# A change to a kernel

A Trainium2 kernel in raw Bass. Each change is traced through the code before it is run; then its result is given, and at the end why.

## The inputs

From the reference program:

~~~python
D_MODEL = 1024
BATCH = 1
SEQ = 256
DEPTH = 2
A_HEADS = 4
A_KEY_DIM = 128
A_VAL_DIM = 128
A_KEY_WIDTH = A_HEADS * A_KEY_DIM
A_WIDTH = A_HEADS * A_VAL_DIM
HGRN_CHUNK = 64
B_WIDTH = D_MODEL - A_WIDTH
B_BLOCKS = 8
B_BLOCK_DIM = B_WIDTH // B_BLOCKS
B_CONV = 4
RG_C = 8.0
C_HEADS = 16
C_HEAD_DIM = D_MODEL // C_HEADS
Q_BLOCK = 128
D_FF = 2816
FFN_CONV = 3
EPS = 1e-6
N_EVEN = (DEPTH + 1) // 2
N_ODD = DEPTH // 2
EVEN_SIZES = (A_KEY_WIDTH, A_KEY_WIDTH, A_WIDTH, A_WIDTH, B_WIDTH, B_WIDTH)
EVEN_IN = sum(EVEN_SIZES)
ODD_SIZES = (D_MODEL, D_MODEL, D_MODEL, C_HEADS)
ODD_IN = sum(ODD_SIZES)
N_MIXERS = 2
N_EVEN_2 = (DEPTH + 1) // 2
N_ODD_2 = DEPTH // 2
MLA_HEADS = 16
QK_NOPE = 64
QK_ROPE = 32
V_DIM = 64
Q_LORA = 384
KV_LORA = 256
MLA_IN = Q_LORA + KV_LORA + QK_ROPE
ROPE_THETA = 10000.0
NEG_INF = -1e30
S5_GROUP = 16
S5_GROUPS = D_MODEL // S5_GROUP
S5_STATE = 64
DT_MIN = 0.001
DT_MAX = 0.1
N_EXPERTS = 8
TOP_K = 2
D_FF_EXPERT = 3584
def setup_inputs(seed=0):
    out = dict(first_inputs(seed))
    for name, value in second_inputs(seed + 1).items():
        if name != "x":
            out[name + "_2"] = value
    return out
def setup_inputs(seed=0):
    import zlib
    import numpy as np
    out = dict(_drawn_inputs(seed))
    spreads = {}
    factors = {'hgrn_lb_logits': 4.924,
     'rg_ba': 8.0,
     'rg_bx': 8.0,
     'ffn_conv_b': 3.364,
     'mix_norm_2': 2.893,
     'mla_q_norm_2': 8.0,
     'mla_kv_norm_2': 5.224,
     's5_lambda_re_2': 64.0,
     's5_lambda_im_2': 26.824,
     's5_log_dt_2': 39.2,
     's5_b_re_2': 59.384,
     's5_b_im_2': 50.248,
     's5_c_re_2': 29.936,
     's5_c_im_2': 51.24,
     'ffn_norm_2': 3.825}
    for name, (base, spread) in spreads.items():
        noise = np.random.default_rng([zlib.crc32(name.encode()), seed]).standard_normal(out[name].shape)
        drawn = base * np.exp(spread * noise) if base else spread * noise
        out[name] = __import__('jax').numpy.asarray(drawn.astype(out[name].dtype))
    for name, factor in factors.items():
        out[name] = (out[name] * factor).astype(out[name].dtype)
    return out
~~~

## The kernel

This version passes the check below. Parts that the changes do not touch are left out, as marked.

~~~python
from contextlib import ExitStack
import numpy as np
import concourse.bass as bass
from concourse import mybir
P = 128
T = 256
D = 1024
KD = D // P
HEADS = 16
HD = D // HEADS
ROPE = 32
EPS = 1e-6
# ... lines 13 to 20 left out
EXPERTS = 8
# ... lines 22 to 26 left out
SLOTS = 4
SLOT = 6144
UNIT_TILES = 6
WORK = 4
# ... lines 31 to 36 stand in the diff
F32 = mybir.dt.float32
ALU = mybir.AluOpType
ACT = mybir.ActivationFunctionType
AX = mybir.AxisListType
TURN_A = 6.28125
TURN_B = float(np.float32(np.floor((2 * np.pi - TURN_A) * 2.0**21) / 2.0**21))
TURN_C = float(np.float32(2 * np.pi - TURN_A - TURN_B))
INV_TURN = float(np.float32(1 / (2 * np.pi)))
# ... lines 45 to 65 left out
UNIT0, LOADED, _n = {}, [], [0] * SLOTS
# ... lines 67 to 112 left out
CST = {}
# ... lines 114 to 118 left out
class Order:
    def __init__(self, eng, sem):
        self.eng, self.sem, self.n = eng, sem, 0
    def mark(self, instruction):
        instruction.then_inc(self.sem, 1)
        self.n += 1
        return self.n
    def wait(self, n=None):
        self.eng.wait_ge(self.sem, self.n if n is None else n)
def build_program(nc, a):
    ctx = ExitStack()
    with ctx:
# ... lines 131 to 134 left out
        slots = [sb(f"slot{i}", [P, SLOT]) for i in range(SLOTS)]
# ... lines 136 to 139 left out
        mixT = sb("mixT", [P, KD, T])
        proj = sb("proj", [P, 20, T])
        vtok = sb("vtok", [P, 2, D])
# ... lines 143 to 148 left out
        wr = sb("wr", [P, KD, EXPERTS])
# ... lines 150 to 153 left out
        tiny = sb("tiny", [P, 24, 8])
        idx = sb("idx", [P, 2, 8], mybir.dt.uint32)
# ... lines 156 to 161 stand in the diff
        chunk_mask = cst[:, CST["chunk"]:CST["chunk"] + T]
        time_row = cst[:, CST["time"]:CST["time"] + T]
        before = cst[:, CST["before"]:CST["before"] + P]
        pair_row = cst[:, CST["pair"]:CST["pair"] + PAIRS]
        iota8 = cst[:, CST["iota8"]:CST["iota8"] + 8]
        def v(name, i, n=1):
            return vec[:, VEC[name] + i:VEC[name] + i + n]
        def part(start, tiles=1):
            return scr[:, start * T:(start + tiles) * T]
        ps = ctx.enter_context(nc.psum_tensor("ps", [P, 8, 512], F32))
# ... lines 172 to 187 left out
        def tokens(n):
            return tok[:, n // 2, n % 2 * 512:n % 2 * 512 + 512]
# ... lines 190 to 193 left out
        small_loaded, late_loaded = sem("small_loaded"), sem("late_loaded")
# ... lines 195 to 198 left out
        slot_loaded = [sem(f"slot_loaded{i}") for i in range(SLOTS)]
        slot_free = sem("slot_free")
        cleared = sem("cleared")
# ... lines 202 to 223 left out
        hg = {n: sem("hg_" + n) for n in (
            "forget", "logf", "bcum", "decay", "exps", "gated", "turned", "taken", "scores",
            "scopied", "masked", "upd", "state", "out", "outtaken", "total",
            "root")}
        rg = {n: sem("rg_" + n) for n in (
# ... lines 229 to 238 stand in the diff
        out_taken = sem("out_taken")
        combined, first_copied = sem("combined"), sem("first_copied")
        moe_up_loaded = [sem(f"moe_up_loaded{i}") for i in range(RING)]
        moe_down_loaded = [sem(f"moe_down_loaded{i}") for i in range(RING)]
# ... lines 243 to 249 stand in the diff
        st = part(24, 6)
        vt = vtok[0:CHUNK].rearrange("p a (b n) -> p (a b) n", n=P)
        kt = yT[0:CHUNK].rearrange("p a (b n) -> p (a b) n", n=P)
        sc = proj[0:CHUNK, 4:8].rearrange("p a n -> p (a n)")
        xc = part(30, 4).rearrange("p (a n) -> p a n", a=4)
        rm = part(34, 4).rearrange("p (a n) -> p a n", a=4)
        ra, gr_, gi_ = proj[:, 8:12], mixT[:, 4:8], sq[:, 4:8]
        gbuf, vbuf, hid = ([part(4 * k + i) for i in range(4)] for k in range(3))
# ... lines 258 to 291 left out
        posf = scr[0:1, 24 * T:25 * T]
        onesrow = scr[0:1, 25 * T:25 * T + P]
# ... lines 294 to 300 left out
        tok = proj[:, 0:8].rearrange("p a n -> p (a n)").rearrange("p (g d) -> p g d", g=2)
        gain_row = yT[:, 0:4].rearrange("p a n -> p (a n)")
        xg = [part(i, 3).rearrange("p (a n) -> p a n", a=KD) for i in (12, 29)]
        ye = part(18, 4)[0:CAP]
        pick = part(22)[:, 0:2 * CAP].rearrange("p (g n) -> p g n", g=2)
        weighted = part(17)[:, 0:2 * CAP].rearrange("p (g n) -> p g n", g=2)
        place = part(23)[0:CAP]
        ysum = part(26, 3).rearrange("p (a n) -> p a n", a=KD)
        posm = part(24)[:, 0:2 * 8].rearrange("p (g n) -> p g n", g=2)
# ... lines 310 to 324 left out
        (LMAX, LD0, LD1, LD2, LSUM, LREC, LB, OML, SPA, SPE, SPL, SPM, SP4, SP8, LG0, LG1, MX0, MX1,
         IX0, IX1, CB0, CB1, GA, GB) = range(24)
        scale_of = {"fox": 1.0, "mla": float(np.float32((HD + ROPE) ** -0.5))}
        at0 = {"fox": 0, "mla": HEADS}
        mix_at = {"fox": KD, "mla": 2 * KD}
        mix0 = {"even_out": 0, "odd_out": KD, "mla_o": 2 * KD}
# ... lines 331 to 336 stand in the diff
            for g in range(2):
                sp.dma_start(xin[:, g], a["x"][g]).then_inc(x_loaded[g], 16)
# ... lines 339 to 342 left out
            sp.dma_start(slots[0][:, 0:first], a["w_even_in"][0, :, 0:first]).then_inc(first_loaded, 16)
            sp.dma_start(slots[0][:, first:], a["w_even_in"][0, :, first:]).then_inc(slot_loaded[0], 16)
            for name in STREAM:
                sizes, u0, w = phase_units(name), UNIT0[name], a["w_" + name]
                def load(u, unit, name=name, sizes=sizes, w=w, u0=u0):
                    sp.wait_ge(slot_free, unit + u0 + 1)
                    sp.dma_start(slots[(u0 + u) % SLOTS][:, 0:sizes[u]],
                                 w[bass.ds(unit, 1), :, 0:sizes[u]].rearrange("o p n -> p (o n)")
                                 ).then_inc(slot_loaded[(u0 + u) % SLOTS], 16)
# ... lines 352 to 356 left out
                for u in range(fours * SLOTS, len(sizes)):
# ... lines 358 to 364 left out
                    if name == "even_in" and u == 1:
                        for dst, small in ((rgw[:, :, :, :], "rgw"), (wf[:, :, :], "wf"),
                                           (wr[:, :, :], "wr"), (pos_i[:, :], "positions")):
                            sp.dma_start(dst, a[small]).then_inc(late_loaded, 16)
# ... lines 369 to 375 left out
            for h in range(RING):
                for s in ring_slots[0:1 if h < 3 else 2]:
                    sp.wait_ge(slot_free, SLOTS + max(n for n in range(len(LOADED))
# ... lines 379 to 397 left out
            for g in range(2):
                sp.wait_ge(out_taken, 2 * (g + 1))
                sp.dma_start(a["out"][g], proj[:, 0:8].rearrange("p a n -> p (a n)")[
                    :, g * D:(g + 1) * D]).then_inc(out_stored, 16)
            sp.wait_ge(out_stored, 32)
        @block.gpsimd
# ... lines 404 to 409 stand in the diff
                               ).then_inc(hg["masked"], 1)
            pool.wait_ge(mix_ready, KD)
# ... lines 412 to 417 stand in the diff
            def squares(name, src, ready, first, at_=0):
                for c in range(dict(NORMS)[name]):
                    act.wait_ge(ready, first + c + 1)
                    act.activation(sq[:, at_ + c], src[:, c], ACT.Square).then_inc(sq_ready, 1)
# ... lines 422 to 523 left out
            def attention(kind):
# ... lines 525 to 540 left out
                def turned(p):
# ... lines 542 to 683 left out
            def s5_mixer():
# ... lines 685 to 692 left out
                def sincos(q):
# ... lines 694 to 697 left out
                    own.wait()
                    act.activation(scs[q % 2], scs[q % 2], ACT.Sin, scale=-TWO_PI_SAFE,
                                   bias=float(np.pi / 2)).then_inc(s5["sincos"], 1)
# ... lines 701 to 709 left out
                for b in range(4):
                    act.wait_ge(s5["bturned"], b + 1)
                    act.activation(vtok[:, b // 2, (b % 2) * 512:(b % 2) * 512 + 512],
                                   ps[:, 4 + b, :], ACT.Copy).then_inc(s5["btaken"], 1)
                act.wait_ge(s5["kernel"], 1)
# ... lines 715 to 723 stand in the diff
                    act.activation(split(proj[:, q]), whole(ps[:, 2 + n % 2, 0:T]), ACT.Copy
                                   ).then_inc(tile_taken, 1)
                    sincos(q)
                for q in range(KD):
                    act.wait_ge(s5["ysum"], q + 1)
# ... lines 729 to 735 left out
            def take_tokens(half):
                act.wait_ge(mo["hturned"], half + 1)
                for g in range(2):
# ... lines 739 to 741 left out
                    if half == 0:
                        own.wait()
                        own.mark(act.activation(col[:, 26 + g:27 + g], col[:, 24 + g:25 + g], ACT.Copy,
                                                bias=EPS, scale=1.0 / D))
                    own.wait()
                if half:
                    for g in range(2):
                        act.activation(col[:, g:g + 1], col[:, 24 + g:25 + g], ACT.Sqrt,
                                       bias=col[:, 26 + g:27 + g], scale=1.0 / D).then_inc(rt["root"], 1)
                for g in range(2):
                    act.activation(vtok[:, g, half * 512:half * 512 + 512], ps[:, g, :], ACT.Copy
                                   ).then_inc(mo["htaken"], 1)
# ... lines 754 to 760 left out
            def experts():
                act.wait_ge(mo["flag"], 1)
                with act.If(act.value_load(crowded[0:1, 0:1], min_val=0, max_val=1) == 1):
                    for b in range(4):
                        act.wait_ge(rt["spread"], b + 1)
                        act.activation(mixT[:, 2 * b:2 * b + 2].rearrange("p a n -> p (a n)"),
                                       ps[:, b, :], ACT.Copy).then_inc(rt["taken"], 1)
                    for b in range(4):
                        act.wait_ge(rt["hturned"], b + 1)
                        for c in (2 * b, 2 * b + 1):
                            act.activation(hT[:, c], ps[:, 4 + b, c % 2 * T:c % 2 * T + T], ACT.Copy,
# ... lines 772 to 774 left out
                with act.Else():
                    experts_gathered()
                    act.activation(stat[:, 0, 0:1], ones[:, 0:1], ACT.Sqrt)
                    act.wait_ge(moe_free, RING + EXPERTS * FE_TILES)
# ... lines 779 to 784 stand in the diff
                act.activation(stat[:, 0, 0:1], ones[:, 0:1], ACT.Sqrt)
                take_tokens(1)
                for b in range(2):
                    act.wait_ge(fin["row"], b + 1)
                    act.activation(gain_row[:, b * 512:(b + 1) * 512], ps[:, 6 + b, :], ACT.Copy
                                   ).then_inc(fin["rowtaken"], 1)
                act.wait_ge(rt["diff"], 2)
                act.activation(tiny[:, GA:GA + 1, 0:2], tiny[:, GA:GA + 1, 0:2], ACT.Exp
                               ).then_inc(rt["exp"], 1)
            def final_norm():
                for g in range(2):
                    for half in range(2):
                        n = 2 * g + half
                        act.wait_ge(fin["tokens"], n + 1)
# ... lines 799 to 801 left out
                        own.wait()
# ... lines 803 to 805 left out
                    own.wait()
                    act.activation(col[:, 4 + g:5 + g], col[:, 25 + 2 * g:26 + 2 * g], ACT.Sqrt,
                                   bias=col[:, 28 + g:29 + g], scale=1.0 / D).then_inc(fin["root"], 1)
            act.wait_ge(cleared, 1)
            own.mark(act.activation(stat[:, 0, 0:1], ones[:, 0:1], ACT.Sqrt))
            for g in range(2):
# ... lines 812 to 814 left out
                own.wait()
                act.activation(col[:, g:g + 1], col[:, 24 + g:25 + g], ACT.Sqrt, bias=EPS,
                               scale=1.0 / D).then_inc(lead_act, 1)
# ... lines 818 to 822 left out
            own.wait()
            own.mark(act.activation(tiny[:, SPE, 0:4], tiny[:, SPA, 0:4], ACT.Exp, scale=-1.0))
            own.wait()
# ... lines 826 to 847 left out
        def _(pe):
# ... lines 849 to 1170 left out
            def values(phase, src, k, n0):
                units = len(phase_units(phase))
                for half in range(2):
# ... lines 1174 to 1182 left out
                    if units == 2 or half == 1:
                        pe.wait_ge(at["vtile"], n0 + 2 * half + 2)
                        pe.sem_inc(slot_free, 1)
            def fox():
# ... lines 1187 to 1194 left out
                for g in range(2):
                    pe.matmul(ps[:, 0, g:g + 1], rstd[0:1, g * P:(g + 1) * P], ones[0:1, 0:1],
                              start=True, stop=True, skip_group_check=True).then_inc(at["rcol"], 1)
                linear("odd_qk", hT, h_ready, H0["n4"], range(3, 16))
                pe.wait_ge(at["fscaled"], 1)
                pe.wait_ge(at["rcoltaken"], 1)
# ... lines 1201 to 1212 left out
            def mla():
                linear("mla_in", hT, h_ready, H0["m0"], range(2))
                presummed_total("m0")
# ... lines 1216 to 1224 stand in the diff
                linear("mla_uk", mnorm[:, 3:5], h_ready, H0["mkv"])
                pe.wait_ge(tile_taken, TILE0["mla_uk"] + 8)
                for i in range(5):
                    if i >= WORK:
                        pe.wait_ge(at["roped"], i - WORK + 1)
                    pe.matmul(work(i), rot, qpe_raw[:, i] if i < 4 else mraw[:, 5], start=True,
                              stop=True, skip_group_check=True).then_inc(at["turned"], 1)
                values("mla_uv", mnorm[:, 3:5], 2, 4)
                pe.wait_ge(at["roped"], 5)
# ... lines 1234 to 1246 left out
            def s5_mixer():
# ... lines 1248 to 1250 left out
                def inputs(q):
                    pe.wait_ge(tile_taken, TILE0["s5_in"] + q + 1)
                    if q:
                        pe.wait_ge(s5["rotated"], q)
# ... lines 1255 to 1262 left out
                    m.then_inc(s5["bu"], 1)
                def outputs(q):
                    if q >= 2:
                        pe.wait_ge(s5["ysum"], q - 1)
# ... lines 1267 to 1281 left out
                def glu(i, chunks):
                    n = TILE0["s5_glu"] + i
                    w = need("s5_glu", i // UNIT_TILES)
                    if chunks[0] == 0:
                        pe.wait_ge(tile_taken, n - 3 if i >= 6 else TILE0["s5_in"] + KD)
                        if i == 2:
                            pe.wait_ge(s5["rotated"], KD)
# ... lines 1289 to 1294 left out
                    if chunks[-1] == KD - 1:
                        m.then_inc(tile_ready, 1)
                        if i % UNIT_TILES == UNIT_TILES - 1 or i == 2 * KD - 1:
                            pe.wait_ge(tile_ready, n + 1)
                            pe.sem_inc(slot_free, 1)
                pe.wait_ge(s5["bbar"], 2)
                for n in range(16):
# ... lines 1302 to 1305 left out
                    if n % 4 == 3:
                        m.then_inc(s5["bturned"], 1)
# ... lines 1308 to 1315 left out
                m.then_inc(s5["kernel"], 1)
                pe.wait_ge(s5["astep"], 2)
                for n in range(16):
                    r, q = divmod(n, 8)
                    if n % 4 == 0:
                        pe.wait_ge(s5["btaken"], n // 4 + 1)
                    m = pe.transpose(ps[:, 4 + n // 4, (n % 4) * P:(n % 4 + 1) * P],
# ... lines 1323 to 1331 stand in the diff
                for q in range(KD):
                    if q + 1 < KD:
# ... lines 1334 to 1349 left out
            def turn_tokens(c):
                pe.wait_ge(x_ready, (X_VERSION["m3"] - 1) * KD + c + 1)
                if c == 4:
                    pe.wait_ge(mo["htaken"], 2)
# ... lines 1354 to 1362 left out
            def router():
                pe.wait_ge(tile_taken, TILE0["s5_glu"] + 2 * KD)
                for c in range(KD):
# ... lines 1366 to 1368 left out
                    if c % 4 == 3:
                        m.then_inc(fin["row"], 1)
# ... lines 1371 to 1381 left out
                return ups[f % RING]
            def down_weights(f, rounds):
# ... lines 1384 to 1389 stand in the diff
                        m = pe.matmul(acc(e)[:, g * P:(g + 1) * P],
                                      tiny[:, CB0 + g, e:e + 1].to_broadcast([P, P]), ident,
                                      start=True, stop=True, skip_group_check=True)
                    if e % 2:
                        m.then_inc(rt["spread"], 1)
# ... lines 1395 to 1428 left out
                pe.wait_ge(moe_free, RING + EXPERTS * FE_TILES)
                pe.sem_inc(acc_ready, KD)
# ... lines 1431 to 1436 left out
            def experts_gathered():
                def gather(e, bank0):
                    pe.wait_ge(mo["pick"], 2 * e + 2)
                    for b in range(2):
                        for k in range(4):
                            c = 4 * b + k
                            for g in range(2):
                                for s in range(0, P, STRIP):
                                    m = pe.matmul(ps[s:s + STRIP, bank0 + b, k * CAP:(k + 1) * CAP],
                                                  vtok[:, g, c * P + s:c * P + s + STRIP],
# ... lines 1447 to 1456 stand in the diff
                        m = pe.transpose(ps[0:CAP, 2 + d // 4, d % 4 * P:d % 4 * P + P], ysum[:, d],
                                         ident)
# ... lines 1459 to 1470 stand in the diff
                def up(e, f, i=0):
                    w = up_weights(f, i + e * (FE_TILES // RING))
                    for k in range(2):
                        for c in range(KD):
                            if f == k == 0:
                                pe.wait_ge(mo["xready"], e * KD + c + 1)
                            for s in range(0, P, STRIP):
# ... lines 1478 to 1482 left out
                def down(e, f, i=0):
                    w = down_weights(f, i + e * (FE_TILES // RING))
                    pe.wait_ge(hid_ready, i * RING + (e * FE_TILES + FT0["moe"] + f + 1))
                    if f == 0 and e:
                        pe.wait_ge(mo["yetaken"], 2 * e)
                    for d in range(KD):
                        for s in range(0, P, STRIP):
                            o = d * P + s
                            m = pe.matmul(y_sum(d)[s:s + STRIP], w[:, o:o + STRIP],
                                          hid[f % 4][:, 0:CAP], start=f == 0 and d % 5 == 0,
                                          stop=f == FE_TILES - 1, skip_group_check=True)
                    m.then_inc(moe_free, 1)
                gather(0, 2)
                up(0, 0)
                for e in range(EXPERTS):
                    for f in range(SINGLE):
# ... lines 1499 to 1516 stand in the diff
                            up(e, f + 1, i)
                            down(e, f, i)
                    if e + 1 < EXPERTS:
                        up(e + 1, 0)
                    down(e, FE_TILES - 1)
                turn_sums(EXPERTS - 1)
# ... lines 1523 to 1529 stand in the diff
                pe.wait_ge(mo["posm"], 2)
                pe.wait_ge(mo["htaken"], 4)
                pe.wait_ge(fin["rowtaken"], 2)
# ... lines 1533 to 1536 left out
            pe.sem_inc(slot_free, SLOTS)
            pe.wait_ge(cleared, 2)
# ... lines 1539 to 1573 left out
        def _(dve):
            own = Order(dve, dve_own)
            def step(instruction):
                own.mark(instruction)
                own.wait()
# ... lines 1579 to 1616 left out
            def hgrn_rglru():
# ... lines 1618 to 1651 left out
                for b in range(4):
                    dve.wait_ge(hg["turned"], b + 1)
# ... lines 1654 to 1656 left out
                for b in range(4):
                    dve.wait_ge(hg["turned"], 4 + b + 1)
# ... lines 1659 to 1663 left out
                dve.tensor_copy(st[:, 0:512], ps[:, 1, :]).then_inc(hg["state"], 1)
                for c in (1, 2):
                    dve.wait_ge(hg["upd"], c + 1)
                    dve.wait_ge(hg["state"], 4 * c - 3)
                    for h in range(A_HEADS):
                        n, last = c * 512 + h * P, h * T + c * CHUNK + CHUNK - 1
                        dve.scalar_tensor_tensor(
                            out=st[:, n:n + P], in0=st[:, n - 512:n - 512 + P],
                            scalar=eb[:, last:last + 1], in1=ps[:, 1 + c, h * P:(h + 1) * P],
                            op0=ALU.mult, op1=ALU.add).then_inc(hg["state"], 1)
# ... lines 1674 to 1691 left out
                for h in range(A_HEADS):
                    t = slice(h * T, (h + 1) * T)
                    dve.wait_ge(hg["root"], h // 2 + 1)
# ... lines 1695 to 1700 stand in the diff
                    dve.wait_ge(tile_taken, 20 + j + 1)
                    dve.tensor_tensor(mixT[:, 4 + j], gi_[:, j], proj[:, 16 + j], ALU.mult
                                      ).then_inc(mix_ready, 1)
            def attention(kind):
                n0 = at0[kind]
# ... lines 1706 to 1721 left out
                def turned(p):
                    dve.wait_ge(at["pturned"], n0 + 2 * p + 2)
                    if p >= 2:
                        dve.wait_ge(at["out"], p0 + p - 1)
                    dve.tensor_copy(pTs[(2 * p + 1) % 4], ps[:, 3, 0:3 * P]
                                    ).then_inc(at["oddtaken"], 1)
# ... lines 1728 to 1754 left out
                dve.tensor_copy(col[:, 0:2], ps[:, 0, 0:2]).then_inc(at["rcoltaken"], 1)
# ... lines 1756 to 1930 left out
            def s5_gain():
# ... lines 1932 to 1936 left out
                dve.wait_ge(s5["trig"], 2)
# ... lines 1938 to 1949 left out
            def spread(n):
                return s5p[:, n, :, None].to_broadcast([P, S5_TILES, 32])
# ... lines 1952 to 1971 left out
            def s5_output_step(r):
                tiles = [[x[:, k].rearrange("p q n -> p (q n)").rearrange("p (t c) -> p t c", c=32)
                          for k in range(2)] for x in (cT, caT)]
                s5_step(tiles[0], tiles[1], "cstep", r)
            def mla():
                add_squares("m0")
                reciprocal("m0")
                for i in range(6):
                    n = TILE0["mla_in"] + i
                    dve.wait_ge(tile_ready, n + 1)
                    dve.tensor_tensor(mraw[:, i], work(n), rstd[:, :], ALU.mult
# ... lines 1983 to 1992 stand in the diff
                dve.wait_ge(at["trig"], 2)
                for i in range(5):
                    dve.wait_ge(at["turned"], i + 1)
                    if i:
                        dve.wait_ge(at["roped"], i)
# ... lines 1998 to 2000 left out
                    dve.tensor_tensor(proj[:, 16 + i] if i < 4 else kpe, tmp[:, 0], tmp[:, 1],
                                      ALU.add).then_inc(at["roped"], 1)
# ... lines 2003 to 2020 left out
            def s5_mixer():
# ... lines 2022 to 2024 left out
                dve.wait_ge(s5["kcopied"], 1)
                k0 = k0T.rearrange("p q n -> p (q n)")
                dve.tensor_tensor(k0, k0, ps[:, 1, T:2 * T], ALU.subtract).then_inc(s5["kernel"], 1)
# ... lines 2028 to 2036 left out
                own.wait()
# ... lines 2038 to 2048 left out
                    dve.tensor_tensor(A, ur, cos_, ALU.mult).then_inc(s5["rotated"], 1)
# ... lines 2050 to 2092 left out
            def router():
# ... lines 2094 to 2100 left out
                own.wait()
                for g in range(2):
                    own.mark(dve.max_index(idx[:, g, :], tiny[:, MX0 + g, :], lg[g]))
                own.wait()
# ... lines 2105 to 2108 left out
                own.wait()
# ... lines 2110 to 2125 left out
                own.wait()
                dve.tensor_scalar(crowded[:, :], tiny[:, LMAX, 0:1], float(CAP), None, ALU.is_gt
                                  ).then_inc(mo["flag"], 1)
                dve.tensor_scalar(posm[:], posm[:], -1.0, None, ALU.add).then_inc(mo["posm"], 2)
                dve.wait_ge(mo["posm"], 2)
# ... lines 2131 to 2136 left out
                for g in range(2):
                    own.mark(dve.tensor_scalar(tiny[:, LG0 + g, :], iota8, tiny[:, IX0 + g, 0:1],
                                               tiny[:, GB, g:g + 1], ALU.is_equal, ALU.mult))
                    own.mark(dve.tensor_scalar(tiny[:, LD0 + g, :], iota8, tiny[:, IX0 + g, 1:2],
                                               tiny[:, GA, g:g + 1], ALU.is_equal, ALU.mult))
                own.wait()
                for g in range(2):
# ... lines 2144 to 2149 stand in the diff
                    dve.tensor_scalar(pick[:, g], count, posm[:, g, e:e + 1], col[:, 2 + g:3 + g],
                                      ALU.is_equal, ALU.mult).then_inc(mo["pick"], 1)
            def final_norm():
                for g in range(2):
                    dve.wait_ge(fin["root"], g + 1)
                    step(dve.reciprocal(col[:, 6 + g:7 + g], col[:, 4 + g:5 + g]))
# ... lines 2156 to 2160 left out
            def experts_gathered():
                count = cst[:, CST["time"] + T // 2:CST["time"] + T // 2 + CAP]
                def take_input(e, bank0):
                    for b in range(2):
                        dve.wait_ge(mo["gathered"], 2 * e + b + 1)
# ... lines 2166 to 2170 left out
                def weights(e):
                    for g in range(2):
                        dve.tensor_scalar(weighted[:, g], count, posm[:, g, e:e + 1],
                                          tiny[:, CB0 + g, e:e + 1], ALU.is_equal, ALU.mult
                                          ).then_inc(mo["weighted"], 1)
                def hidden(e, f):
# ... lines 2177 to 2179 left out
                    dve.tensor_tensor(hid[f % 4][:, 0:CAP], gbuf[f % 4][:, 0:CAP],
                                      pair(f, 1)[:, 0:CAP], ALU.mult).then_inc(hid_ready, 1)
                def take_sums(e):
                    dve.wait_ge(moe_free, RING + (e + 1) * FE_TILES)
                    for d, n in ((0, 5), (5, 3))[0:1 if e == EXPERTS - 1 else 2]:
# ... lines 2185 to 2226 stand in the diff
                    dve.wait_ge(rt["taken"], 4)
                    feed_forward("moe", False)
                    add_accumulated(3)
                    dve.wait_ge(out_turned, 2)
                    for n in range(4):
                        dve.tensor_copy(tokens(n), ps[:, 2 * (n % 2) + n // 2, :]
                                        ).then_inc(fin["tokens"], 1)
# ... lines 2234 to 2248 left out
            own.wait()
# ... lines 2250 to 2304 left out
    out, at = np.zeros((len(sizes), P, max(sizes)), w.dtype), 0
# ... lines 2306 to 2400 left out
def kernel(**inputs):
# ... lines 2402 to 2407 left out
    tensors = {n: nc.dram_tensor("in_" + n, x.shape, _mybir.dt.from_np(x.dtype),
                                 kind="ExternalInput").ap() for n, x in arrays.items()}
# ... lines 2410 to 2413 left out
~~~

## The check

Each version is built for the chip and then run in the instruction-level simulator with its race detector on. The run must end, and the outputs must be finite and agree with the reference within bounds. A version can fail by a data race, a semaphore race, a deadlock, NaN or inf, wrong values, a read of memory that it has not written, or a refusal by the build. The simulator fills memory that was never written with NaN and refuses most reads of bytes that still belong to an earlier tile. The race detector takes semaphore waits and drains, with what follows from them, as order. Queue order serves between TensorE's matmuls and transposes, except in the row-tile case below; on another engine it does not order a compute instruction's write after an earlier compute instruction's read, whatever the distance. It also counts as data races, when nothing orders them, two engines on one PSUM bank and 32-partition quadrant, reads included; two matmuls from different row tiles of one tiling mode into one bank and quadrant; and two Pool instructions in which different Q7 cores both read or both write the same 16 partitions, the cores being counted from each operand's start partition. A wait on an engine's compute instruction covers its earlier compute instructions. Most reads of SBUF or PSUM bytes last written under another tensor's name are refused, padding included.

## Change 1, to the kernel above

~~~diff
--- before.py
+++ after.py
@@ -31,6 +31,8 @@
 UP, DOWN = 2 * D, D
 RING = 4
 SPREAD_AT, PLACE_AT, GATHER_AT, SINGLE = 1, 5, 6, 7
+RETURN_AT = 16
+ZEROED = 16 * (EXPERTS + 1)
 CAP = 96
 FT_UNIT = 2
 STRIP = 64
@@ -156,6 +158,8 @@
         col = sb("col", [P, 32])
         crowded = sb("crowded", [P, 1], mybir.dt.int32)
         pos_i = sb("pos_i", [1, T], mybir.dt.int32)
+        rows_in = nc.dram_tensor("rows_in", (EXPERTS * T, D), F32, kind="Internal").ap()
+        rows_out = nc.dram_tensor("rows_out", (EXPERTS * T, D), F32, kind="Internal").ap()
         ident = cst[:, CST["ident"]:CST["ident"] + P]
         mask = cst[:, CST["mask"]:CST["mask"] + P]
         rot = cst[:, CST["rot"]:CST["rot"] + P]
@@ -229,10 +233,10 @@
             "rate", "conv", "product", "gates", "decay", "square", "root")}
         at = {n: sem("at_" + n) for n in (
             "flog", "maskmade", "biased", "fscaled", "rcol", "rcoltaken", "fbias", "logsig", "c", "vtile", "vtaken", "scores", "max", "exp", "prob",
-            "pturned", "eventaken", "oddtaken", "out", "posrow", "poscol", "reduced", "trig", "turned", "roped")}
+            "pturned", "eventaken", "oddtaken", "out", "reduced", "trig", "turned", "roped")}
         s5 = {n: sem("s5_" + n) for n in (
             "dt", "angle", "mag", "trig", "bbar", "bturned", "btaken", "steps", "phase", "sincos",
-            "astep", "cstep", "kcopied", "kernel", "aturned", "ataken", "bu", "rotated", "state", "y", "ysum", "z")}
+            "astep", "cstep", "kcopied", "kernel", "bu", "rotated", "state", "y", "ysum", "z")}
         rt = {n: sem("rt_" + n) for n in (
             "logits", "sums", "root", "diff", "exp", "comb", "spread", "taken", "diag", "hturned", "weights")}
         fin = {n: sem("fin_" + n) for n in ("tokens", "root", "row", "rowtaken", "ytaken", "yeready")}
@@ -243,7 +247,8 @@
         moe_free = sem("moe_free")
         mo = {n: sem("mo_" + n) for n in (
             "sel", "pos", "posm", "flag", "hturned", "htaken", "pick", "gathered", "xready", "place",
-            "yetaken", "yturned", "yeready", "spread", "added", "weighted", "pturned")}
+            "yetaken", "yturned", "yeready", "spread", "weighted", "pturned", "rows",
+            "scattered", "loaded", "ystored", "returned")}
         out_turned, out_stored = sem("out_turned"), sem("out_stored")
         kh, lf, bc, eb, en, ed = (part(4 * i, 4) for i in range(6))
         qd, kd, ku, oo, rr = lf, en, ed, kh, bc
@@ -331,6 +336,13 @@
         ring_slots = [(len(LOADED) - SLOTS + k) % SLOTS for k in range(2)]
         ups = [slots[ring_slots[h // 3]][:, h % 3 * UP:(h % 3 + 1) * UP] for h in range(RING)]
         downs = [slots[ring_slots[1]][:, UP + h * DOWN:UP + (h + 1) * DOWN] for h in range(RING)]
+        lone = [slots[(len(LOADED) - SLOTS + k) % SLOTS] for k in (2, 3)]
+        hrow = lone[0][:, 0:2 * D].rearrange("p (g d) -> p g d", g=2)
+        xl = [lone[0][0:CAP, 2 * D + i * D:3 * D + i * D] for i in range(2)]
+        returned = lone[1][:, 0:4 * D].rearrange("p (n d) -> p n d", n=4)
+        where = part(25)[:, 16:64].rearrange("p (n c) -> p n c", c=8)
+        slot_row = idx[:, 0, 0:4]
+        no_rows = mixT[0:CAP, 0:4].rearrange("p a n -> p (a n)")
         block = ctx.enter_context(nc.Block())
         @block.sync
         def _(sp):
@@ -404,6 +416,13 @@
         def _(pool):
             pool.memset(ones[:, :], 1.0).then_inc(cleared, 1)
             pool.memset(xbp[:, :, 0:3], 0.0).then_inc(cleared, 1)
+            pool.memset(no_rows, 0.0).then_inc(cleared, 1)
+            pool.wait_ge(late_loaded, 16 * 4)
+            pool.wait_ge(cleared, 3)
+            for e in range(EXPERTS):
+                pool.dma_start(rows_in[e * T:e * T + CAP, :], no_rows).then_inc(mo["scattered"], 16)
+            pool.dma_start(rows_out[(EXPERTS - 1) * T:(EXPERTS - 1) * T + CAP, :], no_rows
+                           ).then_inc(mo["scattered"], 16)
             pool.wait_ge(hg["scopied"], 2)
             pool.affine_select(out=sc, in_=sc, pattern=[[0, 16], [1, CHUNK]], base=0,
                                channel_multiplier=-1, compare_op=ALU.is_ge, fill=0.0
@@ -412,6 +431,30 @@
             for b in (0, 2):
                 pool.tensor_copy(mask3[:, b * P:(b + 1) * P], mask).then_inc(at["maskmade"], 1)
             pool.memset(mask3[:, P:2 * P], 0.0).then_inc(at["maskmade"], 1)
+            def load(e):
+                pool.dma_start(xl[e % 2], rows_in[e * T:e * T + CAP, :]).then_inc(mo["loaded"], 16)
+            pool.wait_ge(mo["scattered"], ZEROED)
+            pool.wait_ge(mo["rows"], 3)
+            for n in range(4):
+                pool.indirect_dma_start(
+                    out=rows_in, out_offset=bass.IndirectOffsetOnAxis(ap=slot_row[:, n:n + 1], axis=0),
+                    in_=hrow[:, n // 2], in_offset=None).then_inc(mo["scattered"], 16)
+            pool.wait_ge(mo["scattered"], ZEROED + 16 * 4)
+            load(1)
+            load(2)
+            for e in range(EXPERTS - 1):
+                pool.wait_ge(mo["yeready"], 2 * e + 2)
+                pool.dma_start(rows_out[e * T:e * T + CAP, :], ye).then_inc(mo["ystored"], 16)
+                if e + 3 < EXPERTS:
+                    pool.wait_ge(mo["gathered"], 2 * (e + 2))
+                    load(e + 3)
+            pool.wait_ge(mo["ystored"], 16 * (EXPERTS - 1))
+            for n in range(4):
+                pool.indirect_dma_start(
+                    out=returned[:, n], out_offset=None, in_=rows_out,
+                    in_offset=bass.IndirectOffsetOnAxis(ap=slot_row[:, n:n + 1], axis=0)
+                    ).then_inc(mo["returned"], 16)
+            pool.wait_ge(mo["returned"], 16 * 4)
         @block.scalar
         def _(act):
             own = Order(act, act_own)
@@ -715,9 +758,9 @@
                 act.activation(k0T.rearrange("p q n -> p (q n)"), ps[:, 1, 0:T], ACT.Copy
                                ).then_inc(s5["kcopied"], 1)
                 for b in range(4):
-                    act.wait_ge(s5["aturned"], b + 1)
+                    act.wait_ge(s5["bturned"], 4 + b + 1)
                     act.activation(aT[:, b // 2, b % 2 * 4:b % 2 * 4 + 4].rearrange(
-                        "p q n -> p (q n)"), ps[:, 4 + b, :], ACT.Copy).then_inc(s5["ataken"], 1)
+                        "p q n -> p (q n)"), ps[:, 4 + b, :], ACT.Copy).then_inc(s5["btaken"], 1)
                 for q in range(KD):
                     n = TILE0["s5_in"] + q
                     act.wait_ge(tile_ready, n + 1)
@@ -779,6 +822,7 @@
                     act.activation(ysum[:, 5:8], ps[:, 1, 0:3 * CAP].rearrange("p (a n) -> p a n", a=3),
                                    ACT.Copy).then_inc(fin["ytaken"], 1)
                     act.wait_ge(mo["yturned"], 2 * EXPERTS)
+                    act.wait_ge(mo["ystored"], 16 * (EXPERTS - 1))
                     act.activation(ye[:, 512:1024], ps[0:CAP, 3, :], ACT.Copy
                                    ).then_inc(fin["yeready"], 1)
             def router():
@@ -1216,9 +1260,9 @@
                 linear("mla_in", hT, h_ready, H0["m0"], range(2, 6))
                 busy(2, 3)
                 total("mq")
-                pe.wait_ge(at["posrow"], 2)
+                pe.wait_ge(at["rcoltaken"], 3)
                 pe.matmul(acc(2), onesrow, posf, start=True, stop=True, skip_group_check=True
-                          ).then_inc(at["poscol"], 1)
+                          ).then_inc(at["rcol"], 1)
                 total("mkv", 3)
                 busy(6, 3)
                 linear("mla_uq", mnorm, h_ready, H0["mq"])
@@ -1323,9 +1367,9 @@
                                      abar[:, r, 4 * q:4 * q + 4, :].rearrange("p t c -> p (t c)"),
                                      ident)
                     if n % 4 == 3:
-                        m.then_inc(s5["aturned"], 1)
+                        m.then_inc(s5["bturned"], 1)
                 projected((0,))
-                pe.wait_ge(s5["ataken"], 4)
+                pe.wait_ge(s5["btaken"], 8)
                 pe.wait_ge(s5["cstep"], 2)
                 inputs(0)
                 pe.wait_ge(s5["kernel"], 2)
@@ -1384,6 +1428,7 @@
                 pe.wait_ge(moe_down_loaded[f % RING], rounds * 16 + 16 * (f // RING + 1))
                 return downs[f % RING]
             def experts_dense():
+                pe.sem_inc(mo["gathered"], 2 * EXPERTS)
                 pe.wait_ge(rt["comb"], 2)
                 for e in range(EXPERTS):
                     for g in range(2):
@@ -1447,10 +1492,22 @@
                                                   pick[:, g], start=g == 0, stop=g == 1,
                                                   skip_group_check=True)
                         m.then_inc(mo["gathered"], 1)
+                def turn_rows(e, bank0):
+                    pe.wait_ge(mo["loaded"], 16 * e)
+                    pe.wait_ge(mo["yeready"], 2 * (e - 1))
+                    for b in range(2):
+                        for k in range(4):
+                            for s in range(0, P, STRIP):
+                                o = (4 * b + k) * P + s
+                                m = pe.matmul(ps[s:s + STRIP, bank0 + b, k * CAP:(k + 1) * CAP],
+                                              xl[e % 2][:, o:o + STRIP], ident[0:CAP, 0:CAP],
+                                              start=True, stop=True, skip_group_check=True)
+                        m.then_inc(mo["gathered"], 1)
                 def turn_sums(e):
                     if e < EXPERTS - 1:
                         pe.wait_ge(mo["yetaken"], 2 * e + 2)
                     else:
+                        pe.wait_ge(mo["place"], 1)
                         pe.wait_ge(mo["yetaken"], 2 * e + 1)
                         pe.wait_ge(fin["ytaken"], 1)
                     for d in range(KD):
@@ -1459,12 +1516,12 @@
                         if d % 4 == 3:
                             m.then_inc(mo["yturned"], 1)
                 def turn_place(e):
-                    pe.wait_ge(mo["weighted"], 2 * e + 2)
-                    pe.wait_ge(mo["added"], e * 4 + 2)
+                    pe.wait_ge(mo["weighted"], 2)
+                    pe.wait_ge(mo["yeready"], 2 * e)
                     for g in range(2):
                         m = pe.transpose(ps[0:CAP, 2, g * P:(g + 1) * P], weighted[:, g], ident)
                     m.then_inc(mo["pturned"], 1)
-                def spread(e, n, bank):
+                def spread(n, bank):
                     pe.matmul(ps[:, bank, :], place[:, n // 2 * P:n // 2 * P + P],
                               ye[:, n % 2 * 512:n % 2 * 512 + 512], start=True, stop=True,
                               skip_group_check=True).then_inc(mo["spread"], 1)
@@ -1499,18 +1556,10 @@
                         up(e, f + 1)
                         if e and f == SPREAD_AT - 1:
                             turn_sums(e - 1)
-                        if e and SPREAD_AT <= f < SPREAD_AT + 4:
-                            n = f - SPREAD_AT
-                            if n == 0:
-                                pe.wait_ge(mo["yeready"], 2 * e)
-                                pe.wait_ge(mo["place"], e)
-                            pe.wait_ge(mo["added"], (e - 1) * 4 + n + 1)
-                            spread(e - 1, n, 2 + n % 2)
-                        if f == PLACE_AT:
+                        if f == PLACE_AT and e == EXPERTS - 1:
                             turn_place(e)
                         if f == GATHER_AT and e + 1 < EXPERTS:
-                            pe.wait_ge(mo["place"], e + 1)
-                            gather(e + 1, 2)
+                            turn_rows(e + 1, 2)
                         down(e, f)
                     with pe.Fori(0, (FE_TILES - 1 - SINGLE) // RING) as i:
                         for f in range(SINGLE, SINGLE + RING):
@@ -1523,7 +1572,7 @@
                 pe.wait_ge(mo["yeready"], 2 * EXPERTS - 1)
                 pe.wait_ge(fin["yeready"], 1)
                 for n in range(4):
-                    spread(EXPERTS - 1, n, 4 + n)
+                    spread(n, 4 + n)
             def experts():
                 pe.sem_inc(moe_free, RING)
                 pe.wait_ge(mo["flag"], 1)
@@ -1695,6 +1744,8 @@
                     step(dve.reciprocal(rr[:, t], rr[:, t]))
                     step(dve.scalar_tensor_tensor(out=oo[:, t], in0=oo[:, t], scalar=v("hgrn_norm", h),
                                                   in1=rr[:, t], op0=ALU.mult, op1=ALU.mult))
+                    if h == 0:
+                        dve.wait_ge(mo["scattered"], ZEROED)
                     dve.tensor_tensor(mixT[:, h], oo[:, t], proj[:, 12 + h], ALU.mult
                                       ).then_inc(mix_ready, 1)
                 for j in range(RG_TILES):
@@ -1983,10 +2034,10 @@
                                       ).then_inc(tile_taken, 1)
                 dve.wait_ge(tile_taken, TILE0["mla_in"] + 6)
                 dve.wait_ge(late_loaded, 16 * 4)
-                dve.tensor_copy(posf, pos_i[:, :]).then_inc(at["posrow"], 1)
-                dve.memset(onesrow, 1.0).then_inc(at["posrow"], 1)
+                dve.tensor_copy(posf, pos_i[:, :]).then_inc(at["rcoltaken"], 1)
+                dve.memset(onesrow, 1.0).then_inc(at["rcoltaken"], 1)
                 pre_norm("mq", mraw, mnorm, "q_norm", 0)
-                dve.wait_ge(at["poscol"], 1)
+                dve.wait_ge(at["rcol"], 3)
                 step(dve.tensor_scalar(ang, acc(2), v("inv_freq", 0), None, ALU.mult))
                 reduce_angle(red, ang, turns).then_inc(at["reduced"], 1)
                 pre_norm("mkv", mraw[:, 3:5], mnorm[:, 3:5], "kv_norm", 0)
@@ -2144,6 +2195,21 @@
                     dve.tensor_tensor(tiny[:, CB0 + g, :], tiny[:, LG0 + g, :], tiny[:, LD0 + g, :],
                                       ALU.add).then_inc(rt["comb"], 1)
                 dve.wait_ge(rt["comb"], 2)
+                slot_rows()
+            def slot_rows():
+                for g in range(2):
+                    for k in range(2):
+                        own.mark(dve.scalar_tensor_tensor(
+                            out=where[:, 2 * g + k, :], in0=iota8, scalar=tiny[:, IX0 + g, k:k + 1],
+                            in1=posm[:, g], op0=ALU.is_equal, op1=ALU.mult))
+                own.wait()
+                step(dve.tensor_reduce(where[:, 4, 0:4], where[:, 0:4, :], AX.X, ALU.add))
+                step(dve.scalar_tensor_tensor(
+                    out=where[:, 5, 0:4].rearrange("p (g k) -> p g k", g=2),
+                    in0=tiny[:, IX0:IX0 + 2, 0:2], scalar=float(T),
+                    in1=where[:, 4, 0:4].rearrange("p (g k) -> p g k", g=2),
+                    op0=ALU.mult, op1=ALU.add))
+                dve.tensor_copy(slot_row[:, :], where[:, 5, 0:4]).then_inc(mo["rows"], 1)
             def picks(e):
                 count = cst[:, CST["time"] + T // 2:CST["time"] + T // 2 + CAP]
                 for g in range(2):
@@ -2185,42 +2251,49 @@
                         dve.tensor_copy(ysum[:, d:d + n], ps[:, d // 5, 0:n * CAP].rearrange(
                             "p (a n) -> p a n", a=n)).then_inc(mo["yetaken"], 1)
                 def take_turned(e):
+                    if e:
+                        dve.wait_ge(mo["ystored"], 16 * e)
                     for b in range(1 if e == EXPERTS - 1 else 2):
                         dve.wait_ge(mo["yturned"], 2 * e + b + 1)
                         dve.tensor_copy(ye[:, b * 512:(b + 1) * 512], ps[0:CAP, 2 + b, :]
                                         ).then_inc(mo["yeready"], 1)
-                def add(e, n, bank):
-                    dve.wait_ge(mo["spread"], e * 4 + n + 1)
-                    so_far = tokens(n) if e else vtok[:, n // 2, n % 2 * 512:n % 2 * 512 + 512]
-                    return dve.tensor_tensor(tokens(n), so_far, ps[:, bank, :], ALU.add)
+                def add(n, bank):
+                    dve.wait_ge(mo["spread"], n + 1)
+                    return dve.tensor_tensor(tokens(n), tokens(n), ps[:, bank, :], ALU.add)
+                def add_returned(n):
+                    g, k = divmod(n, 2)
+                    step(dve.scalar_tensor_tensor(
+                        out=tok[:, g], in0=returned[:, n], scalar=tiny[:, (GB, GA)[k], g:g + 1],
+                        in1=tok[:, g] if k else vtok[:, g], op0=ALU.mult, op1=ALU.add))
                 take_input(0, 2)
+                dve.wait_ge(mo["htaken"], 4)
+                for g in range(2):
+                    dve.tensor_scalar(hrow[:, g], vtok[:, g], col[:, 2 + g:3 + g], None, ALU.mult
+                                      ).then_inc(mo["rows"], 1)
                 for e in range(EXPERTS):
                     for f in range(FE_TILES):
                         hidden(e, f)
                         if e and f == SPREAD_AT - 1:
                             take_turned(e - 1)
-                        if e and SPREAD_AT <= f < SPREAD_AT + 4:
-                            n = f - SPREAD_AT
-                            add(e - 1, n, 2 + n % 2).then_inc(mo["added"], 1)
-                        if f == PLACE_AT - 2:
-                            if e:
-                                dve.wait_ge(mo["pturned"], e)
+                        if e == EXPERTS - 1 and RETURN_AT <= f < RETURN_AT + 4:
+                            if f == RETURN_AT:
+                                dve.wait_ge(mo["returned"], 16 * 4)
+                            add_returned(f - RETURN_AT)
+                        if f == PLACE_AT - 2 and e == EXPERTS - 1:
                             weights(e)
-                            if e + 1 < EXPERTS:
-                                dve.wait_ge(mo["gathered"], 2 * e + 2)
-                                picks(e + 1)
-                        if f == PLACE_AT:
-                            dve.wait_ge(mo["pturned"], e + 1)
+                        if f == PLACE_AT and e == EXPERTS - 1:
+                            dve.wait_ge(mo["pturned"], 1)
                             dve.tensor_copy(place, ps[0:CAP, 2, 0:T]).then_inc(mo["place"], 1)
                         if f == GATHER_AT and e + 1 < EXPERTS:
                             take_input(e + 1, 2)
                     take_sums(e)
                 take_turned(EXPERTS - 1)
                 for n in range(4):
-                    add(EXPERTS - 1, n, 4 + n).then_inc(fin["tokens"], 1)
+                    add(n, 4 + n).then_inc(fin["tokens"], 1)
             def experts():
-                dve.sem_inc(mo["added"], 2)
                 with dve.If(dve.value_load(crowded[0:1, 0:1], min_val=0, max_val=1) == 1):
+                    dve.sem_inc(mo["rows"], 2)
+                    dve.sem_inc(mo["yeready"], 2 * EXPERTS)
                     for g in range(2):
                         dve.tensor_scalar(mixd[g], ident, col[:, 2 + g:3 + g], None, ALU.mult
                                           ).then_inc(rt["diag"], 1)
~~~

### Trace

**Step 1. Hunks in order.**
- Constants: RETURN_AT = 16, ZEROED = 16 * 9 = 144.
- DRAM tensors: `rows_in` and `rows_out`, each 2048 x 1024 fp32.
- Semaphores: `posrow`, `poscol`, `aturned`, `ataken` and `added` go. `rows`, `scattered`, `loaded`, `ystored` and `returned` come.
- Views: `hrow`, two `xl` buffers, `returned`, `where`, `slot_row`, `no_rows`.
- Pool: zeroes DRAM rows, scatters four times, loads rows per expert, stores `ye` per expert, gathers four times.
- ACT: s5 names are merged, and `ye`'s second half waits for `ystored`.
- PE: position names are merged, dense adds `gathered`, `turn_rows` replaces later `gather` calls, and `turn_place` and `spread` run only for expert 7.
- DVE: a `scattered` wait before `mixT`, merged position names, `slot_rows`, `hrow`, `add_returned`, and crowded-branch increments.

**Step 2. Space and slot reuse.** `hrow` takes columns 0 to 2047 of `lone[0]`. `xl[0]` takes 2048 to 3071 and `xl[1]` 3072 to 4095. `returned` takes 4096 of 6144 columns in `lone[1]`. The ring uses the other two slots; `downs` ends at 2048 + 4096 = 6144. Could glu matmuls still read `lone`? DVE writes `hrow` after `take_input(0, 2)`, which waits for `gathered`, and PE issues that gather after glu. A wait on a PE instruction covers its earlier ones, so this closes.

**Step 3. Zero rows.** `no_rows` is 96 x 1024. Pool waits `cleared` 3 after three memsets. Eight input DMAs and one output DMA add 144. DVE waits for ZEROED before `mixT[:, 0]`. Could the later scatters fill that wait? Pool issues them only after its own `wait_ge(mo["scattered"], ZEROED)`, so no. The earlier `cleared` waits, 1 and 2, are met by Pool's ordered memsets. `late_loaded` 64 is the total of four DMAs.

**Step 4. Merged names.** `rcoltaken` reaches 1 in fox, then DVE takes it to 3 before PE's `wait_ge(..., 3)`. `rcol` is 2 from the two printed matmuls, then 3, for DVE's wait. `bturned` is raised four times by each s5 transpose loop, so ACT waits for 5 to 8; `btaken` then reaches 8. Each counter has one engine raising it.

**Step 5. Indices.** For token row p and choice k, `where` holds posm on the chosen expert and zero elsewhere. The reduction gives the position, and 256 times the expert is added. With position 5 in expert 3 the row is 773. Uncrowded positions stay below 96, inside both the zeroed and the stored block. `slot_row` overwrites idx after the expert numbers have been used, since `slot_rows` reads `tiny[:, IX0 + g]`. Each `step` waits for completion. `where` occupies part(25) columns 16 to 63, clear of posm in part(24) and ysum from 26. Any other name on part(25) in the omitted lines cannot be judged. The four scatters write distinct rows. Whether the detector resolves indirect rows is not stated.

**Step 6. Gates.** LG0 pairs choice 0 with GB, and LD0 pairs choice 1 with GA. `(GB, GA)[k]` matches. The expert 7 block of `rows_out` is zero, so a returned expert 7 row adds nothing there. The final `spread` then adds it once through `place`. `tok` is first written with k = 0 from `vtok`, then accumulated.

**Step 7. ye.** Store e waits `yeready` 2e + 2. `take_turned(1)` waits `ystored` 16 before writing `ye`, and store 1 cannot start until `yeready` 4. The last ACT write waits 112, the full total. Each intermediate value therefore has one DMA outstanding, which is sound.

**Step 8. Banks 2 and 3.** `turn_rows(1)` waits `yeready` 0. The previous reader is `take_input(0, 2)`; `up(0, 0)` waits `xready`, presumably raised by it. For e = 2 the wait is 2, so both turned halves have been copied out. `turn_place(7)` waits 14, and `turn_sums(7)` now waits `place` 1. The removed `added` waits guarded spreads that no longer run for experts 0 to 6.

**Step 9. Overwriting xl.** `load(3)` writes `xl[1]`, last read by `turn_rows(1)`, which brings `gathered` to 4. Pool waits 2 * (0 + 2) = 4. `load(7)` waits 12, reached by `turn_rows(5)`. The overwrite direction is ordered.

**Step 10. Filling xl: which increments meet the wait?** Pool runs `load(1)` and `load(2)` back to back, with nothing between:
`pool.dma_start(xl[e % 2], ...).then_inc(mo["loaded"], 16)`.
PE waits `pe.wait_ge(mo["loaded"], 16 * e)`, which is 16 for `turn_rows(1)`. Two DMAs now share one counter. The Trainium skill, on why a DMA increments by 16, says each engine posts its own +1, and that with two in flight on one semaphore a wait for the first can pass on early increments of the second. For example, 12 increments from `load(1)` and 4 from `load(2)` make 16, with part of `xl[1]` not landed. Does another wait close it? `yeready` is needed at 0, and `gathered` and `rows` do not follow from `load(1)`'s completion. PE's intervening expert 0 work gives time, not order.

**Step 11. Does it recur?** For `turn_rows(2)` the wait is 32. `load(3)` is issued after `yeready` 2 and `gathered` 4, neither of which depends on `load(2)` landing. So 32 can also be mixed from `load(2)` and `load(3)`. A middle trip, `turn_rows(4)` at 64, has `load(5)` issued after `gathered` 8 with `load(4)` possibly open. Only the last, `turn_rows(7)` at 112, needs every increment. Elsewhere this kernel keeps a semaphore per slot (`slot_loaded[i]`, `moe_up_loaded[i]`) and splits `first_loaded` from `slot_loaded[0]`. Being on one Pool queue does not help, since each engine posts its own +1 and the increments of two DMAs in flight can still mix in the count.

**Step 12. Other shared counters.** `returned` waits for 64, all four. `scattered` waits for 208, all. In the crowded branch `rows` gets 1 + 2, `yeready` 16 and `gathered` 16, enough for Pool's waits to end. No deadlock appears.

**Step 13. Weighing.** Values, indices and progress come out right. The fault present on every schedule of the uncrowded branch is the `loaded` wait at 16, which increments of two unordered DMAs can meet. The unlanded `xl` read is the same fault seen from the data side, but the wait is ambiguous first. The forecast is a semaphore race, with a small chance that the simulator treats one Pool queue as ordered.

Verdict before the run: it fails with a semaphore race (chance of passing: 21 in 100).

### Result

The version failed with a semaphore race.

~~~text
SemaphoreRace: PE (I-7393) waits for semaphore $251 mo_loaded >= 16, which can be met by Pool (I-388) (incremented it to 16) and also by Pool (I-389) (incremented it to 32): on hardware the wait may pass after either.
~~~

## Trying a fix

Step 10 found this: I-388 is likely `load(1)` and I-389 `load(2)`, both raising `mo_loaded` while PE waits for 16. Step 11's later waits share it. Each load must be issued after the previous one's full count; a wait inside Pool's `load` covers all seven.

~~~diff
--- before.py
+++ after.py
@@ -433,4 +433,5 @@
             pool.memset(mask3[:, P:2 * P], 0.0).then_inc(at["maskmade"], 1)
             def load(e):
+                pool.wait_ge(mo["loaded"], 16 * (e - 1))
                 pool.dma_start(xl[e % 2], rows_in[e * T:e * T + CAP, :]).then_inc(mo["loaded"], 16)
             pool.wait_ge(mo["scattered"], ZEROED)
~~~

Exactly e - 1 loads precede `load(e)`, so Pool's new wait needs all their increments, and those of `load(e)` follow the ones that PE's wait for 16 * e counts. The loads need nothing issued after them, so no deadlock should appear, and no semaphore is added. `ystored`, `scattered` and `returned` are already ordered or waited for in full. The remaining risk is a second fault, such as a data race in left-out lines, that this message hid. Chance of passing: 77 in 100.

The patched version passed the check.

The run confirms that one wait in `load` removes the race and lets the simulated run end with right values, though the patched version was not run on a chip. The patch cures the fault. The try misnames one load: PE's wait for 16 * e counts the increments of `load(e)` too, and it is those of `load(e + 1)` that now follow the ones it counts. The wait for `load(1)` is for 0 and holds nothing. It gives up the overlap of two loads in flight: Pool stands still until load e - 1 has landed. A semaphore per `xl` buffer would keep that overlap; no run tested it.

## Why change 1 failed

The Trainium skill's page on DMA, on why a DMA increments by 16, decides the case: SDMA engines post their increments separately, so two DMAs in flight on one semaphore can mix in an intermediate count. Before the change `gather` read `vtok` behind `mo["pick"]`, which DVE raises, so no DMA stood in that path.

A chip could be harmed. PE could transpose `xl[1]` before all its rows had arrived, and the skill reports stale data observed on trn2 from such a shared count. How often this kernel would meet it is not run; expert 0's long PE work may make it rare but does not order it.

The trace in hindsight. The forecast before the first run was right, and by the right cause. Step 10 decided it, and its recurrence in step 11 recounts correctly.

Step 13 is false where it says "Values, indices and progress come out right". Pool has no branch on `crowded`, so its final gathers also run there. If expert 0 is the crowded one, its position 96 names `rows_out` row 96, while only rows 0 to 95 of its block are stored; that row was never written. The printed users of `returned` stand in the uncrowded branch, so what is shown is a read of unwritten memory, which the check refuses, and not a wrong output. The patched version does not close this, and neither message nor pass reports it.

Step 8 guesses with "presumably raised by it", and step 5 leaves other users of `part(25)` open, though `st` and `onesrow` lie on it in printed lines. The pass shows no fault at either place, but the lines that would settle them are left out.

Step 9 looks at the uncrowded branch alone. In the crowded branch `gathered` and `yeready` are raised at once, so before the patch `load(3)` could write `xl[1]` with `load(1)` still in flight; the wait in `load` orders these too.

To carry over. When a change issues several DMAs on one semaphore and a consumer waits for an intermediate multiple of 16, check that each DMA which that wait does not count is issued after the wait, or after the full count of those that the wait counts. Otherwise give DMAs that can be in flight together separate semaphores.
